# A change to a kernel

A Trainium2 kernel in Tile. Each change is traced through the code before it is run; then its result is given, and at the end why.

## The inputs

From the reference program:

~~~python
D_MODEL = 1024
BATCH = 1
SEQ = 1024
DEPTH = 1
MIX_WIDTH = D_MODEL
HEAD_DIM = 64
NSA_HEADS = 8
NSA_KV_GROUPS = 2
HEADS_PER_GROUP = NSA_HEADS // NSA_KV_GROUPS
NSA_WIDTH = NSA_HEADS * HEAD_DIM
KV_WIDTH = NSA_KV_GROUPS * HEAD_DIM
CONV_WIDTH = MIX_WIDTH - NSA_WIDTH
CONV_GROUPS = CONV_WIDTH // HEAD_DIM
CONV_K = 3
CMP_STRIDE = 16
CMP_BLOCK = 2 * CMP_STRIDE
CMP_HIDDEN = 128
SLC_BLOCK = 64
SLC_TOPK = 8
WINDOW = 256
Q_BLOCK = 64
FORCE_BONUS = 1.0e4
N_BUCKETS = 32
MAX_DISTANCE = 128
MEM_HEADS = 4
MEM_HEAD_DIM = 64
MEM_WIDTH = MEM_HEADS * MEM_HEAD_DIM
MEM_LEN = 256
FFN_HIDDEN = -(-8 * D_MODEL // (3 * 256)) * 256
RMS_EPS = 1e-6
NEG_INF = -1e30
IN_SIZES = (NSA_WIDTH,) + (KV_WIDTH,) * 6 + (3 * NSA_HEADS,) + (CONV_WIDTH,) * 3
IN_WIDTH = sum(IN_SIZES)
IN_SPLITS = tuple(int(s) for s in np.cumsum(IN_SIZES)[:-1])
kernel_name = "hymba_nsa_shortconv_hybrid"
_drawn_inputs = setup_inputs
def setup_inputs(seed: int = 0) -> dict:
    key = jax.random.key(seed)
    ks = jax.random.split(key, 24)
    f32 = jnp.float32
    nrm = lambda k, shape, fan_in: jax.random.normal(k, shape, f32) * fan_in ** -0.5
    gain = lambda k, shape: 1.0 + 0.05 * jax.random.normal(k, shape, f32)
    return {
        "x": jax.random.normal(ks[0], (BATCH, SEQ, D_MODEL), f32),
        "mem": jax.random.normal(ks[1], (BATCH, MEM_LEN, D_MODEL), f32),
        "rel_bias": 0.3 * jax.random.normal(ks[2], (NSA_HEADS, N_BUCKETS), f32),
        "norms": gain(ks[3], (DEPTH, 6, D_MODEL)),
        "mem_norm": gain(ks[4], (DEPTH, D_MODEL)),
        "gn_nsa": gain(ks[5], (DEPTH, NSA_WIDTH)),
        "gn_conv": gain(ks[6], (DEPTH, CONV_WIDTH)),
        "w_in": nrm(ks[7], (DEPTH, D_MODEL, IN_WIDTH), D_MODEL),
        "w_out": nrm(ks[8], (DEPTH, MIX_WIDTH, D_MODEL), MIX_WIDTH),
        "cmp_pe": 0.1 * jax.random.normal(ks[9], (DEPTH, CMP_BLOCK, HEAD_DIM), f32),
        "cmp_k_w1": nrm(ks[10], (DEPTH, CMP_BLOCK * HEAD_DIM, CMP_HIDDEN), CMP_BLOCK * HEAD_DIM),
        "cmp_k_w2": nrm(ks[11], (DEPTH, CMP_HIDDEN, HEAD_DIM), CMP_HIDDEN),
        "cmp_v_w1": nrm(ks[12], (DEPTH, CMP_BLOCK * HEAD_DIM, CMP_HIDDEN), CMP_BLOCK * HEAD_DIM),
        "cmp_v_w2": nrm(ks[13], (DEPTH, CMP_HIDDEN, HEAD_DIM), CMP_HIDDEN),
        "conv_w": nrm(ks[14], (DEPTH, CONV_K, CONV_WIDTH), CONV_K),
        "mem_wq": nrm(ks[15], (DEPTH, D_MODEL, MEM_WIDTH), D_MODEL),
        "mem_wkv": nrm(ks[16], (DEPTH, D_MODEL, 2 * MEM_WIDTH), D_MODEL),
        "mem_wo": nrm(ks[17], (DEPTH, MEM_WIDTH, D_MODEL), MEM_WIDTH),
        "ffn_wg": nrm(ks[18], (DEPTH, D_MODEL, FFN_HIDDEN), D_MODEL),
        "ffn_wu": nrm(ks[19], (DEPTH, D_MODEL, FFN_HIDDEN), D_MODEL),
        "ffn_wd": nrm(ks[20], (DEPTH, FFN_HIDDEN, D_MODEL), FFN_HIDDEN),
    }
def setup_inputs(seed=0):
    import zlib
    import numpy as np
    out = dict(_drawn_inputs(seed))
    spreads = {}
    factors = {}
    for name, (base, spread) in spreads.items():
        noise = np.random.default_rng([zlib.crc32(name.encode()), seed]).standard_normal(out[name].shape)
        drawn = base * np.exp(spread * noise) if base else spread * noise
        out[name] = __import__('jax').numpy.asarray(drawn.astype(out[name].dtype))
    for name, factor in factors.items():
        out[name] = (out[name] * factor).astype(out[name].dtype)
    return out
~~~

## The kernel

This version passes the check below. Parts that the changes do not touch are left out, as marked.

~~~python
from contextlib import ExitStack
import numpy as np
import concourse.bass as bass
import concourse.tile as tile
from concourse import mybir
from concourse._compat import with_exitstack
F32 = mybir.dt.float32
F32R = mybir.dt.float32r
AF = mybir.ActivationFunctionType
OP = mybir.AluOpType
AX = mybir.AxisListType
PSUM = bass.MemoryType.PSUM
DRAM = bass.MemoryType.DRAM
P = 128
D = 1024
S = 1024
NT = S // P
KT = D // P
H = 8
G = 2
DH = 64
NBLK = 16
NEG = -1e30
EPS = 1e-6
FH = 2816
FT = FH // P
MEMN = 256
MH = 4
BUCKET_START = [0, 1, 2, 3, 4, 5, 6, 7, 8, 9, 10, 11, 12, 13, 14, 15, 16, 19, 21, 24, 27, 31,
                35, 40, 46, 52, 59, 67, 77, 87, 99, 113]
C_Q, C_KC, C_VC, C_KS, C_VS, C_KW, C_VW, C_GL, C_CB, C_CC, C_CX = (
    0, 512, 640, 768, 896, 1024, 1152, 1280, 1304, 1816, 2328)
def _bucket(d):
    return int(np.searchsorted(np.asarray(BUCKET_START), d, side="right")) - 1
# ... lines 35 to 56 left out
def hymba_kernel(ctx: ExitStack, tc: tile.TileContext, a, out: bass.AP):
    nc = tc.nc
    V, A, Gp, T, Y = nc.vector, nc.scalar, nc.gpsimd, nc.tensor, nc.sync
    def pool(st, name, bufs=1, side="left", space=None):
        kw = {"space": space} if space is not None else {"side": side}
        if space is not DRAM:
            kw["reuse_waits"] = "tile"
        return st.enter_context(tc.tile_pool(name=name, bufs=bufs, **kw))
    def f(t):
        return t.bitcast(F32)
    def dram(name, shape, dt=F32):
        return dpool.tile(shape, dt, name=name)
    def bcast_rows(ap, n):
        return bass.AP(tensor=ap.tensor, offset=ap.offset, ap=[[0, P], [1, n]])
# ... lines 71 to 74 left out
    ident = const.tile([P, P], F32, name="ident")
    Y.dma_start(ident, a["ident"])
    cols = const.tile([P, 44], F32, name="cols")
    ones = const.tile([P, P], F32, name="ones")
    Gp.memset(ones, 1.0)
    def gain(pl, ap, name):
        t = pl.tile([P, D], F32, name=name, bufs=1)
        Y.dma_start(t, bcast_rows(ap, D))
        return t
    def rsqrt(pl, ssq, n, w, name):
        v = pl.tile([P, w], F32, name=name + "v")
        V.tensor_scalar(v, ssq, -0.5 / n, -0.5 * EPS, op0=OP.mult, op1=OP.add)
        y = pl.tile([P, w], F32, name=name + "y")
# ... lines 88 to 96 left out
    def split(hi, lo, src, lo_eng=None):
        A.activation(hi, src, AF.Copy)
        (lo_eng or V).tensor_tensor(lo, src, f(hi), OP.subtract)
    def mm3(ps, lh, ll, rh, rl, start, stop):
        T.matmul(ps, lh, rh, start=start, stop=False)
        T.matmul(ps, lh, rl, start=False, stop=False)
        T.matmul(ps, ll, rh, start=False, stop=stop)
    def pre_norm(pl, x_t, g_t, n=D):
        junk = pl.tile([P, n], F32, name="h")
        ssq = small.tile([P, 1], F32, name="ssq")
        A.activation(junk, x_t, AF.Square, accum_out=ssq)
        r = rsqrt(small, ssq, n, 1, "pre")
        V.scalar_tensor_tensor(junk, x_t, r, g_t, op0=OP.mult, op1=OP.mult)
        return junk
    def transpose_split(psp, h, hi, lo, tok):
        for c in range(2):
            ps = psp.tile([P, 4, P], F32, name="tr") if psp is not None else bank("t", (P, 4, P))
            for k in range(4):
                T.transpose(ps[:, k, :], h[:, (4 * c + k) * P:(4 * c + k + 1) * P], ident)
            split(hi[:, 4 * c:4 * c + 4, tok], lo[:, 4 * c:4 * c + 4, tok], ps)
    def transpose_copy(psp, h, dst, tok):
        for c in range(2):
            ps = psp.tile([P, 4, P], F32, name="tr") if psp is not None else bank("t", (P, 4, P))
            for k in range(4):
                T.transpose(ps[:, k, :], h[:, (4 * c + k) * P:(4 * c + k + 1) * P], ident)
            A.activation(dst[:, 4 * c:4 * c + 4, tok], ps, AF.Copy)
    def post_norm(pl, ps, x_t, g_t):
        junk = pl.tile([P, D], F32, name="h")
        ssq = small.tile([P, 1], F32, name="ssq")
        A.activation(junk, ps, AF.Square, accum_out=ssq)
        r = rsqrt(small, ssq, D, 1, "post")
        V.scalar_tensor_tensor(junk, ps, r, g_t, op0=OP.mult, op1=OP.mult)
        V.tensor_tensor(x_t, x_t, junk, OP.add)
    def load_w(pl, src, n=P, name="w", kt=KT, lo_eng=None, bufs=None):
        raw = pl.tile([P, kt, n], F32, name=name + "r", bufs=bufs)
        Y.dma_start(raw, src.rearrange("(k p) c -> p k c", p=P))
        hi = pl.tile([P, kt, n], F32R, name=name + "h", bufs=bufs)
        lo = pl.tile([P, kt, n], F32R, name=name + "l", bufs=bufs)
        split(hi, lo, raw, lo_eng or Gp)
        return hi, lo
    w_in, norms = a["w_in"], a["norms"]
    ORD = list(range(NT))
# ... lines 139 to 146 left out
    at = pool(at_stack, "attn_const")
    vst = at.tile([P, NT, 2, G, P], F32R, name="vst")
    gates = at.tile([P, NT, H, 3], F32, name="gates")
    kcst = at.tile([P, G, DH], F32R, name="kcst")
    vcs = at.tile([DH, G, DH], F32, name="vcs")
    ct = at.tile([P, H, 120], F32, name="ct")
    rc = at.tile([P, NT], F32, name="rc")
    addc = at.tile([P, 4, NBLK], F32, name="addc")
# ... lines 155 to 157 left out
    with ExitStack() as st:
        hp = pool(st, "hT", side="right")
        hh = hp.tile([P, KT, S], F32R, name="hh")
        hl = hp.tile([P, KT, S], F32R, name="hl")
        pmm = pool(st, "pmm", bufs=4, space=PSUM)
        ptr = pool(st, "ptr", bufs=2, space=PSUM)
        with ExitStack() as s2:
            xp = pool(s2, "xp", bufs=3, side="right")
            wvp = pool(s2, "wvp", side="right")
            vg = 2 * P + 24
            wvr = wvp.tile([P, KT, vg], F32, name="wvr")
            g0 = gain(wvp, norms[0, 0], "g0")
            xs = []
            for i in range(NT):
                x_t = xp.tile([P, D], F32, name="x")
# ... lines 173 to 180 left out
                if i == 1:
                    wvh = wvp.tile([P, KT, vg], F32R, name="wvh")
                    wvl = wvp.tile([P, KT, vg], F32R, name="wvl")
                    split(wvh, wvl, wvr, Gp)
            cin = wvp.tile([44, P], F32, name="cin")
# ... lines 186 to 190 left out
            ps = ptr.tile([P, 44], F32, name="tr")
            T.transpose(ps, cin, ident[:44, :44])
            V.tensor_copy(cols, ps)
            for i in range(NT):
                tok = slice(i * P, (i + 1) * P)
                ps = pmm.tile([P, vg], F32, name="mm")
# ... lines 197 to 204 left out
            V.reciprocal(gf, gf)
        wst = pool(st, "wst", bufs=2, side="right")
        prep_stack = st.enter_context(ExitStack())
        prp = pool(prep_stack, "prep", side="right")
        prep_q = []
# ... lines 210 to 214 left out
        def prep_step():
            if prep_done:
                Gp.dma_start(*prep_done.pop())
            if prep_live:
                raw, sc, dst = prep_live.pop()
                hl_ = prp.tile([P, 2, D], F32R, name="phl", bufs=2)
# ... lines 221 to 230 left out
            if prep_q:
                src, sc, dst = prep_q.pop(0)
                raw = prp.tile([P, D], F32, name="praw")
                Y.dma_start(raw.rearrange("p (k c) -> p k c", k=KT) if len(src.shape) == 3 else raw, src)
                prep_live.append((raw, sc, dst))
        def proj_t(c0, post):
            wh, wl = load_w(wst, w_in[0, :, c0:c0 + P])
            prep_n[0] += 1
            if prep_n[0] % 2 == 0:
                prep_step()
            pss = [pmm.tile([P, 512], F32, name="mm") for _ in range(2)]
            for k in range(KT):
                for n in range(2):
                    tok = slice(n * 512, (n + 1) * 512)
                    mm3(pss[n], wh[:, k, :], wl[:, k, :], hh[:, k, tok], hl[:, k, tok], k == 0, k == KT - 1)
            for n in range(2):
                post(n, pss[n], slice(n * 512, (n + 1) * 512))
        with ExitStack() as s2:
            cp = pool(s2, "conv", side="right")
            for c in range(4):
                cct = cp.tile([P, S], F32, name="cct")
                u = cp.tile([P, S + 2], F32, name="u")
                y = cp.tile([P, S], F32, name="y")
                oc = cp.tile([P, S], F32, name="oc")
                V.memset(u[:, 0:2], 0.0)
                def post_cc(n, ps, tok):
                    A.activation(cct[:, tok], ps, AF.Copy)
                def post_cx(n, ps, tok):
                    V.tensor_tensor(u[:, n * 512 + 2:n * 512 + 514], ps, cct[:, tok], OP.mult)
                def post_cb(n, ps, tok):
                    V.tensor_tensor(oc[:, tok], ps, y[:, tok], OP.mult)
# ... lines 262 to 268 left out
                ocs = cp.tile([P, 2, S], F32R, name="ocs", bufs=2)
# ... lines 270 to 273 left out
                if c == 0:
                    sqc = prp.tile([P, S], F32, name="sqc")
# ... lines 276 to 279 left out
        def conv_stat():
            ps = ptr.tile([P, NT], F32, name="tr")
            for i in range(NT):
                T.matmul(ps[:, i:i + 1], sqc[:, i * P:(i + 1) * P], ones[:, 0:1], start=True, stop=True)
            V.tensor_copy(rc, rsqrt(prp, ps, 512, NT, "gc"))
        with ExitStack() as s2:
            cp = pool(s2, "cmp", side="right")
            peT = cols[:, 28:44]
            w2k = cp.tile([P, 2, DH], F32, name="w2k")
            w2v = cp.tile([P, DH], F32, name="w2v")
# ... lines 290 to 293 left out
            def cmp_proj(kind, c0, w1n):
                w1 = cp.tile([P, 16, P], F32, name="w1")
                Y.dma_start(w1, a[w1n][0].rearrange("(c q) e -> q c e", q=P))
                xc = cp.tile([P, G, S + 32], F32, name="xc")
# ... lines 298 to 300 left out
                def post_x(n, ps, tok):
                    for g in range(G):
                        A.activation(xc[0:64, g, tok], ps[g * 64:(g + 1) * 64, :], AF.Copy)
                        lo = 1 if n == 0 else 0
                        V.tensor_copy(xc[64:P, g, n * 512 - 1 + lo:n * 512 + 511], ps[g * 64:(g + 1) * 64, lo:])
                proj_t(c0, post_x)
                st_c[kind] = (w1, xc)
            def cmp_hidden(kind):
                w1, xc = st_c[kind]
                ph = ptr.tile([P, G, 65], F32, name="tr")
# ... lines 311 to 314 left out
                pb = cp.tile([P, 1], F32, name="pb")
                V.tensor_copy(pb, ph[:, 0, 64:65])
                hx = cp.tile([P, G, 64], F32, name="hx")
                ht = cp.tile([P, G, 64], F32, name="ht")
# ... lines 319 to 327 left out
            def cmp_out(kind):
                hx = st_c[kind]
                if kind == "k":
                    pk = ptr.tile([P, G, 64], F32, name="tr")
# ... lines 332 to 336 left out
                else:
                    pk = ptr.tile([DH, G, DH], F32, name="tr")
# ... lines 339 to 341 left out
            def proj_q(c):
                g = c // 2
                rg = slice(g * 64, g * 64 + 64)
                qt = cp.tile([P, 2, S], F32R, name="qt")
                ql = cp.tile([P, 2, S], F32R, name="ql")
                def post_q(n, ps, tok):
                    for j in range(2):
                        r, o = slice(j * 64, j * 64 + 64), slice(64 - j * 64, P - j * 64)
                        A.activation(qt[r, j, tok], ps[r, :], AF.Copy, scale=0.125)
                        A.activation(qt[o, j, tok], ps[r, :], AF.Copy, scale=0.125)
                        V.scalar_tensor_tensor(ql[rg, j, tok], ps[r, :], 0.125, f(qt[r, j, tok]),
                                               op0=OP.mult, op1=OP.subtract)
# ... lines 354 to 356 left out
            rb = cp.tile([H, 32], F32, name="rb")
            Y.dma_start(rb, a["rel_bias"])
            oh = cp.tile([33, 512], F32, name="oh")
            Y.dma_start(oh, a["oh"])
            ohc = cp.tile([33, 16, P], F32, name="ohc")
            Y.dma_start(ohc.rearrange("p m q -> p (m q)"), a["ohc"])
            rbs = cp.tile([H, 32], F32, name="rbs")
            V.tensor_scalar(rbs, rb, rb[:, 31:32], None, op0=OP.subtract)
            rbT = cp.tile([33, H], F32, name="rbT")
            V.memset(rbT[32:33, :], NEG)
            rbB = cp.tile([33, H, P], F32, name="rbB")
            def tables():
                ps = ptr.tile([32, H], F32, name="tr")
# ... lines 370 to 372 left out
                ps = ptr.tile([P, 16, H], F32, name="tr")
# ... lines 374 to 378 left out
                for h in range(H):
                    ps = ptr.tile([P, 512], F32, name="tr")
                    T.matmul(ps, rbB[:, h, :], oh, start=True, stop=True)
                    tb = cp.tile([P, 512], F32, name="tb", bufs=2)
# ... lines 383 to 393 left out
            gm = prp.tile([P, D], F32, name="praw")
            Y.dma_start(gm, bcast_rows(a["mem_norm"][0], D))
            mx, mh = (prp.tile([P, 2, D], F32, name="phl", bufs=2) for _ in range(2))
# ... lines 397 to 401 left out
            for i in range(2):
                ssq = small.tile([P, 1], F32, name="ssq")
# ... lines 404 to 408 left out
        kst = {br: kp.tile([P, G, S], F32R, name="k" + br) for br in ("s", "w")}
        ap1 = pool(at_stack, "ap1")
        wb = ap1.tile([P, H, 384], F32, name="wb")
        Y.dma_start(wb, bass.AP(tensor=tab_d.tensor, offset=tab_d.offset + 127,
                                ap=[[511, P], [P * 512, H], [1, 384]]))
        zb = ap1.tile([P, NBLK], F32, name="zb")
        Gp.memset(zb, 0.0)
        def proj_k(br, c0):
            def post_k(n, ps, tok):
                for g in range(G):
                    r, o = slice(g * 64, g * 64 + 64), slice(64 - g * 64, P - g * 64)
                    split(kst[br][r, g, tok], kst[br][o, g, tok], ps[r, :])
            proj_t(c0, post_k)
        with ExitStack() as s2:
            mk = pool(s2, "mkv", side="right", bufs=2)
            wkv = a["mem_wkv"]
            mth = mk.tile([P, KT, MEMN], F32R, name="mth", bufs=1)
            mtl = mk.tile([P, KT, MEMN], F32R, name="mtl", bufs=1)
            wvh = mk.tile([P, KT, MEMN], F32R, name="wvh", bufs=1)
            wvl = mk.tile([P, KT, MEMN], F32R, name="wvl", bufs=1)
            kk = mk.tile([P, 2, MH, MEMN], F32R, name="kk", bufs=1)
            raw = prp.tile([P, KT, MEMN], F32, name="phl", bufs=2)
# ... lines 431 to 435 left out
            for c in range(2):
                wh, wl = load_w(wst, wkv[0, :, c * P:(c + 1) * P])
                ps = pmm.tile([P, MEMN], F32, name="mm")
# ... lines 439 to 446 left out
            for mt in range(2):
                m = slice(mt * P, (mt + 1) * P)
                ps = pmm.tile([P, MH, DH], F32, name="mm")
# ... lines 450 to 452 left out
                vv = mk.tile([P, MH, P], F32R, name="vv", bufs=1)
# ... lines 454 to 461 left out
    gn = mp.tile([P, NT], F32, name="gn", bufs=1)
    def big_tile():
        return big.tile([P, 4, 512], F32, name="big")
    wos = {}
    def load_wo(k):
        wos[k] = t = big_tile().bitcast(F32R)
        for n in range(2):
            raw = ap2.tile([P, 512], F32, name="wraw")
            Y.dma_start(raw, a["w_out"][0, k * P:(k + 1) * P, n * 512:(n + 1) * 512])
            if k >= 4:
                split(t[:, n, :], t[:, 2 + n, :], raw, Gp)
            else:
                col = cols[:, 12 + k:13 + k]
                A.activation(t[:, n, :], raw, AF.Copy, scale=col)
                V.scalar_tensor_tensor(t[:, 2 + n, :], raw, col, f(t[:, n, :]), op0=OP.mult, op1=OP.subtract)
    ap2 = pool(at_stack, "ap2", bufs=2)
    with ExitStack() as st:
        ap3 = pool(st, "ap3", bufs=3, side="right")
        pss = pool(st, "pss", bufs=3, space=PSUM)
        pst = pool(st, "pst", bufs=3, space=PSUM)
        psf = pool(st, "psf", bufs=1, space=PSUM)
        pso = pool(st, "pso", bufs=1, space=PSUM)
        def cmp_stage(i):
            qi = ap2.tile([P, H + 4, P], F32R, name="qi")
            Gp.dma_start(qi, q_d[:, :, i * P:(i + 1) * P])
            pg2 = [pss.tile([P, 4, DH], F32, name="s") for _ in range(G)]
# ... lines 488 to 492 left out
            pc = ap2.tile([P, H, DH], F32, name="pc")
            nm = ap2.tile([P, H], F32, name="cnm")
            sm = ap2.tile([P, H], F32, name="csm")
# ... lines 496 to 506 left out
            if i >= 4:
                ph = ap2.tile([P, G, DH], F32, name="ph")
                V.tensor_reduce(ph, pc.rearrange("p (g j) n -> p g n j", g=G), axis=AX.X, op=OP.add)
                sc = ap2.tile([P, G, NBLK], F32, name="sc")
# ... lines 511 to 515 left out
                mb = ap2.tile([P, G, NBLK], F32, name="mb")
                m8 = ap2.tile([P, G, 8], F32, name="m8")
# ... lines 518 to 523 left out
        def near_stage(i, g, mb):
            if mb is None:
                return None
            nt = ap2.tile([P, 4, 4, 64], F32, name="nt")
            Gp.tensor_tensor(nt, wb[:, 4 * g:4 * g + 4, P:384].rearrange("p h (b e) -> p h b e", e=64),
                             mb[:, g, 2 * i - 2:2 * i + 2].unsqueeze(1).unsqueeze(3).broadcast_to([P, 4, 4, 64]),
                             OP.add)
            return nt
        def soft_stage(i, h0, qi, mb, nt):
            g = h0 // 4
            W = (i + 1) * P
            nl = max(0, i - 1) * P
            w0 = max(0, i - 2)
            WW = (i + 1 - w0) * P
            psel = ap3.tile([P, 2, S], F32, name="psel")
            pwin = ap3.tile([P, 2, 384], F32, name="pwin")
            nm = ap3.tile([P, 2, 2], F32, name="nm")
            sm = ap3.tile([P, 2, 2], F32, name="sm")
            far_b = mb[:, g, :] if mb is not None else zb
            gr = slice(g * 64, g * 64 + 64)
            def qk(br, h, c0, w):
                ps = pss.tile([P, 512], F32, name="s")
                T.matmul(ps[:, :w], qi[:, h, :], kst[br][:, g, c0:c0 + w], start=True, stop=False)
                T.matmul(ps[:, :w], qi[gr, H + h % 4, :], kst[br][gr, g, c0:c0 + w], start=False, stop=True)
                return ps
# ... lines 549 to 557 left out
                def ttr(dst, src, tab):
                    nonlocal first
                    V.tensor_tensor_reduce(out=dst, in0=src, in1=tab, scale=-1.0,
                                           scalar=1e20 if first else nm[:, 0, j:j + 1],
                                           op0=OP.add, op1=OP.min, accum_out=nm[:, 0, j:j + 1])
                    first = False
# ... lines 564 to 589 left out
        def pv_stage(i, h0, pc, psel, pwin, w0):
            g = h0 // 4
            po = pso.tile([P, 2, P], F32, name="o")
            pof = po.rearrange("p h q -> p (h q)")
            ps = pst.tile([DH, 2, P], F32, name="t")
            for j in range(2):
                T.transpose(ps[:, j, :], pc[:, h0 + j, :], ident)
            ptc = ap3.tile([DH, 2, P], F32, name="ptc")
            A.activation(ptc, ps, AF.Copy)
            units = [(pwin, 1, kt, kt - w0) for kt in range(w0, i + 1)] + [(psel, 0, kt, kt) for kt in range(i + 1)]
            for u in range(0, len(units), 2):
                pair = units[u:u + 2]
                n = len(pair)
                ps = pst.tile([P, 2, 2, P], F32, name="t")
# ... lines 604 to 606 left out
                th = ap3.tile([P, 2, 2, P], F32R, name="pth")
                tl = ap3.tile([P, 2, 2, P], F32R, name="ptl")
# ... lines 609 to 616 left out
            if h0 == 0:
                ons[i] = ap2.tile([P, 4, P], F32, name="on")
            tmp = ap2.tile([64, 2, P], F32, name="otmp", bufs=1)
# ... lines 620 to 628 left out
        SKEW = 2
        FILL = [4, 6, 8, 10, 13, 16, 16, 16, 16]
        def run_soft(n):
            if n >= len(tasks):
                return
            i, h0 = tasks[n]
            g = h0 // 4
            qi, pc, mb = cmps[i]
            if h0 % 4 == 0:
                nts[i, g] = near_stage(i, g, mb)
            soft[n] = soft_stage(i, h0, qi, mb, nts[i, g])
            nx = ORD.index(i) + 1
            if h0 == 2 and nx < NT:
                cmps[ORD[nx]] = cmp_stage(ORD[nx])
        oct_ = {}
        def fill(m):
# ... lines 645 to 647 left out
            if n == 0:
                mhl = ap2.tile([P, 2, 4, P], F32R, name="mhl", bufs=1)
# ... lines 650 to 653 left out
            ps = psf.tile([P, 512], F32, name="f")
# ... lines 655 to 657 left out
            stg = ap2.tile([P, 512], F32, name="stg", bufs=1)
# ... lines 659 to 666 left out
        for n, (i, h0) in enumerate(tasks):
            run_soft(n + SKEW)
            pv_stage(i, h0, cmps[i][1], *soft.pop(n))
            if h0 == H - 2:
                sq = ap2.tile([P, 4, P], F32, name="sq", bufs=1)
                A.activation(sq, ons[i], AF.Square)
                pn = psf.tile([P, 1], F32, name="f")
# ... lines 674 to 683 left out
    HALF = [slice(ORD[4 * n] // 4 * 512, ORD[4 * n] // 4 * 512 + 512) for n in range(2)]
# ... lines 685 to 691 left out
    BK = {"p": 2, "t": 2, "s": 2, "o": 2}
    pm = pool(early, "psm", bufs=2, space=PSUM)
    def bank(tag, shape=(P, 512)):
        return pm.tile(list(shape), F32, name=tag, bufs=BK[tag])
    wm = [lb.tile([P, 2, D], F32R, name=f"wm{k}") for k in range(2)]
    g3 = lb.tile([P, D], F32, name="g3")
    g4 = lb.tile([P, D], F32, name="g4")
    wq = [em.tile([P, 2, KT, P], F32R, name=f"wq{c}") for c in range(2)]
    g1 = em.tile([P, D], F32, name="g1")
    kmh = lt.tile([P, MH, MEMN], F32R, name="kmh", bufs=1)
    kml = lt.tile([P, MH, MEMN], F32R, name="kml", bufs=1)
    vm = lt.tile([P, 2, MH, P], F32R, name="vm", bufs=1)
    h3 = {}
    ld, mrg, prj, hs, h2, qms, prs, oms, pws, h4, r2 = ({} for _ in range(11))
    def tok_of(n):
        return slice(ORD[n] * P, (ORD[n] + 1) * P)
    def u_consts():
        for c in range(2):
            Gp.dma_start(wq[c].rearrange("p x k c -> p x (k c)"), wq_d[c])
        for t, src in ((kmh, km_d[:, 0]), (kml, km_d[:, 1]), (vm, vm_d), (wm[0], wm_d[0]), (wm[1], wm_d[1])):
            Gp.dma_start(t, src)
        Y.dma_start(g3, bcast_rows(norms[0, 3], D))
        Y.dma_start(g4, bcast_rows(norms[0, 4], D))
    def u_load(n):
        on = mp.tile([P, 4, P], F32, name="on")
        Y.dma_start(on, on_d[ORD[n]])
        pt = em.tile([P, D], F32, name="pt", bufs=2)
        Y.dma_start(pt, pc_d[ORD[n]])
        x_t = lb.tile([P, D], F32, name="x", bufs=3)
        Y.dma_start(x_t, a["x"][0, tok_of(n), :])
        ld[n] = on, pt, x_t
    def u_merge(n):
        on = ld[n][0]
        mh = mp.tile([P, 4, P], F32R, name="mh")
        ml = mp.tile([P, 4, P], F32R, name="ml")
        split(mh, ml, on)
        mrg[n] = mh, ml
    def u_proj(n):
        mh, ml = mrg.pop(n)
        prj[n] = [bank("p") for _ in range(2)]
        for c in range(2):
            for k in range(4):
                w = wos[k]
                mm3(prj[n][c], mh[:, k, :], ml[:, k, :], w[:, c, :], w[:, 2 + c, :], k == 0, k == 3)
    def norm(x_t, junk):
        ssq = small.tile([P, 1], F32, name="ssq")
        A.activation(junk, x_t, AF.Square, accum_out=ssq)
        return rsqrt(small, ssq, D, 1, "rn")
    def u_post(n):
        _, pt, x_t = ld.pop(n)
        y = lb.tile([P, D], F32, name="h", bufs=1)
# ... lines 743 to 752 left out
        ssq = small.tile([P, 1], F32, name="ssq")
        A.activation(y, x_t, AF.Square, accum_out=ssq)
        r2[n] = rsqrt(lb, ssq, D, 1, f"q{n}")
    def u_h2(n):
        g, t = divmod(n, 2)
        if t == 0:
            h2[g] = (em.tile([P, KT, 2 * P], F32R, name="h2h"), em.tile([P, KT, 2 * P], F32R, name="h2l"))
        transpose_split(None, hs.pop(n), *h2[g], slice(t * P, (t + 1) * P))
    def u_q(g):
# ... lines 762 to 766 left out
        qm = lt.tile([P, MH, 2 * P], F32R, name="qm", bufs=1)
# ... lines 768 to 774 left out
    def u_soft(n):
        g, t = divmod(n, 2)
        qm, tok = qms[g], slice(t * P, (t + 1) * P)
        nm = small.tile([P, MH], F32, name="mnm")
        sm = small.tile([P, MH], F32, name="msm")
        pr = lt.tile([P, MH, MEMN], F32, name="pr", bufs=3)
        for h0 in range(0, MH, 2):
# ... lines 782 to 787 left out
            for j in range(2):
                h = h0 + j
                A.activation(pr[:, h, :], ps[:, j, :], AF.Exp, bias=nm[:, h:h + 1], scale=r2[n],
                             accum_out=sm[:, h:h + 1])
        V.reciprocal(sm, sm)
        for h in range(MH):
            (V if h % 2 else Gp).tensor_scalar(pr[:, h, :], pr[:, h, :], sm[:, h:h + 1], 1.0,
                                               op0=OP.mult, op1=OP.mult)
        prs[n] = pr
    def u_pv(g, hp):
        if hp == 0:
            oms[g] = lt.tile([P, 2, 2 * P], F32, name="om", bufs=1)
        om = oms[g]
        po = bank("o", (P, 2, 2 * P))
        for j in range(2):
            h = 2 * hp + j
            pt = bank("t", (P, 2, 2, P))
            for mt in range(2):
                for t in range(2):
                    T.transpose(pt[:, mt, t, :], prs[2 * g + t][:, h, mt * P:(mt + 1) * P], ident)
            th = lt.tile([P, 2, 2 * P], F32R, name="pth")
            tl = lt.tile([P, 2, 2 * P], F32R, name="ptl")
            split(th.rearrange("p m q -> p (m q)"), tl.rearrange("p m q -> p (m q)"),
                  pt.rearrange("p m t q -> p (m t q)"))
            for mt in range(2):
                T.matmul(po[:, j, :], vm[:, mt, h, :], th[:, mt, :], start=mt == 0, stop=False)
                T.matmul(po[:, j, :], vm[:, mt, h, :], tl[:, mt, :], start=False, stop=mt == 1)
        tmp = lt.tile([64, 2, 2 * P], F32, name="otmp", bufs=1)
        A.activation(tmp, po[64:P], AF.Copy)
        for j in range(2):
            V.tensor_tensor(om[j * 64:j * 64 + 64, hp, :], po[0:64, j, :], tmp[:, j, :], OP.add)
        if hp == 1:
            omh = lb.tile([P, 2, 2 * P], F32R, name="omh")
            oml = lb.tile([P, 2, 2 * P], F32R, name="oml")
            split(omh, oml, om)
            oms[g] = (omh, oml)
    def u_out(n):
        g, t = divmod(n, 2)
        loc = slice(t * P, (t + 1) * P)
        omh, oml = oms[g]
        x_t = lb.tile([P, D], F32, name="xr", bufs=2)
        Y.dma_start(x_t, x1_d[tok_of(n), :])
        ps = [bank("o") for _ in range(2)]
        for c in range(2):
            for k in range(2):
                cc = slice(c * 512, (c + 1) * 512)
                mm3(ps[c], omh[:, k, loc], oml[:, k, loc], wm[k][:, 0, cc], wm[k][:, 1, cc], k == 0, k == 1)
        pws[n] = ps, x_t
    def u_fin(n):
        ps, x_t = pws.pop(n)
        y = lb.tile([P, D], F32, name="h2", bufs=2)
        ssq = small.tile([P, 2], F32, name="ssq2")
        for c in range(2):
            A.activation(y[:, c * 512:c * 512 + 512], ps[c], AF.Square, accum_out=ssq[:, c:c + 1])
        V.tensor_tensor(ssq[:, 0:1], ssq[:, 0:1], ssq[:, 1:2], OP.add)
        r = rsqrt(small, ssq[:, 0:1], D, 1, "rn")
        for c in range(2):
            cc = slice(c * 512, c * 512 + 512)
            V.scalar_tensor_tensor(y[:, cc], ps[c], r, g3[:, cc], op0=OP.mult, op1=OP.mult)
        V.tensor_tensor(x_t[:, 0:640], x_t[:, 0:640], y[:, 0:640], OP.add)
        Gp.tensor_tensor(x_t[:, 640:D], x_t[:, 640:D], y[:, 640:D], OP.add)
        Y.dma_start(x2_d[tok_of(n), :], x_t)
        r = norm(x_t, y)
        V.scalar_tensor_tensor(y, x_t, r, g4, op0=OP.mult, op1=OP.mult)
        h4[n] = y
    def u_h3(n):
        half, t = divmod(n, 4)
        if t == 0:
            h3[half] = [big_tile(), big_tile()]
        y = h4.pop(n)
        for c in range(2):
            ps = bank("t", (P, 4, P))
            for k in range(4):
                T.transpose(ps[:, k, :], y[:, (4 * c + k) * P:(4 * c + k + 1) * P], ident)
            A.activation(h3[half][c][:, :, t * P:(t + 1) * P], ps, AF.Copy)
    units = {"L": u_load, "M": u_merge, "P": u_proj, "N": u_post, "X": u_h2, "Q": u_q, "S": u_soft,
             "V": lambda m: u_pv(*divmod(m, 2)), "O": u_out, "F": u_fin, "Z": u_h3}
    def run(text):
        for w in text.split():
            units[w[0]](int(w[1:]))
    Y.dma_start(g1, bcast_rows(norms[0, 1], D))
    def front(g):
        for n in (2 * g, 2 * g + 1):
            run(f"L{n} M{n} P{n} N{n}")
    def query(g):
        run(f"X{2 * g} X{2 * g + 1} Q{g}")
    front(0)
    u_consts()
    query(0)
    run("S0 S1")
    front(1)
    run("V0 V1")
    query(1)
    for g in range(4):
        a_, b_ = 2 * g, 2 * g + 1
        c_, d_ = a_ + 2, b_ + 2
        if g < 2:
            front(g + 2)
        if g < 3:
            run(f"S{c_} S{d_}")
        run(f"O{a_} F{a_} O{b_} F{b_}")
        if g < 2:
            query(g + 2)
        if g < 3:
            run(f"V{c_} V{d_}")
        run(f"Z{a_} Z{b_}")
    early.close()
    mp_stack.close()
    HF = FT // 2
    pg = pool(ctx, "pg", bufs=8, space=PSUM)
    hid_d = [dram(f"hid_d{j}", [P, S]) for j in range(FT)]
    ta, tb = HALF
    with ExitStack() as st:
        ffs = pool(st, "ffs", bufs=5, side="right")
        bp = pool(st, "ffb")
        sp1 = pool(st, "ffo", bufs=2)
        bop = {}
        def put_b(nm, src, eng):
            hi, lo = (big_tile().bitcast(F32R) if nm + x in ("T1l", "T3l", "T4l", "B22l") else
                      bp.tile([P, 4, 512], F32R, name=nm + x) for x in "hl")
            for k in range(4):
                split(hi[:, k, :], lo[:, k, :], src[:, k, :], eng)
            bop[nm] = hi, lo
        (a0, a1), (b0, b1) = h3[0], h3[1]
        put_b("B11", a0, V)
        put_b("B21", a1, V)
        def build_t():
            hi = bp.tile([P, 4, 512], F32R, name="T2h")
            lo = bp.tile([P, 4, 512], F32R, name="T2l")
            for k in range(4):
                x0, x1, x2, x3 = a0[:, k, :], b0[:, k, :], a1[:, k, :], b1[:, k, :]
                V.tensor_tensor(x0, x1, x0, OP.subtract)
                tmp = ffs.tile([P, 512], F32, name="raw", bufs=10)
                V.tensor_tensor(tmp, x3, x0, OP.subtract)
                split(hi[:, k, :], lo[:, k, :], tmp, V)
                Gp.tensor_tensor(x1, x3, x1, OP.subtract)
                Gp.tensor_tensor(x2, x2, tmp, OP.subtract)
            bop["T2"] = hi, lo
            put_b("T3", b0, V)
            put_b("T1", a0, V)
            put_b("B22", b1, V)
            put_b("T4", a1, V)
        def ff_prod(src, nm, eng):
            ps = pg.tile([P, 512], F32, name="m")
            hi = ffs.tile([P, 4, P], F32R, name="ah")
            lo = ffs.tile([P, 4, P], F32R, name="al")
            split(hi, lo, src, eng)
            bh, bl = bop[nm]
            for k in range(4):
                mm3(ps, hi[:, k, :], lo[:, k, :], bh[:, k, :], bl[:, k, :], k == 0, k == 3)
            return ps
        GU = (("g", "ffn_wg"), ("u", "ffn_wu"))
        for j in range(HF):
            t, raw = {}, {}
            s1 = sp1.tile([P, S], F32, name="sg", bufs=3)
            s2 = sp1.tile([P, S], F32, name="sg", bufs=3)
            for w, wn in GU:
                for q, (c, k0) in {"11": (j, 0), "12": (j, 4), "21": (j + HF, 0), "22": (j + HF, 4)}.items():
                    r = ffs.tile([P, 4, P], F32, name="raw", bufs=10)
                    Y.dma_start(r, a[wn][0, k0 * P:(k0 + 4) * P, c * P:(c + 1) * P].rearrange("(k p) c -> p k c", p=P))
                    raw[w, q] = r
            def put(w, dst, src0, src1):
                if w == "g":
                    V.tensor_tensor(dst, src0, src1, OP.add)
                    A.activation(dst, dst, AF.Silu)
                else:
                    tmp = sp1.tile([P, 512], F32, name="tmp")
                    V.tensor_tensor(tmp, src0, src1, OP.add)
                    Gp.tensor_tensor(dst, dst, tmp, OP.mult)
            for w, _ in GU:
                m = ff_prod(raw[w, "11"], "B11", V)
                t[w, 1] = sp1.tile([P, 512], F32, name="t1")
                A.activation(t[w, 1], m, AF.Copy)
            for w, _ in GU:
                put(w, s1[:, ta], ff_prod(raw[w, "12"], "B21", Gp), t[w, 1])
            if j == 0:
                build_t()
                pre = [big_tile() for _ in range(2)]
                for n in range(8):
                    Y.dma_start(pre[n // 4][:, n % 4, :], a["ffn_wd"][0, n * P:(n + 1) * P, 0:512])
                late = pool(st, "ffl", bufs=2)
            for w, _ in GU:
                s3 = late.tile([P, 4, P], F32, name="s3")
                t[w, "s3"] = s3
                Gp.tensor_tensor(s3, raw[w, "11"], raw[w, "21"], OP.subtract)
                Gp.tensor_tensor(raw[w, "21"], raw[w, "21"], raw[w, "22"], OP.add)
                Gp.tensor_tensor(raw[w, "11"], raw[w, "21"], raw[w, "11"], OP.subtract)
            for w, _ in GU:
                m = ff_prod(raw[w, "11"], "T2", V)
                V.tensor_tensor(t[w, 1], t[w, 1], m, OP.add)
                Gp.tensor_tensor(raw[w, "12"], raw[w, "12"], raw[w, "11"], OP.subtract)
            for w, _ in GU:
                m = ff_prod(t[w, "s3"], "T3", V)
                t[w, 3] = late.tile([P, 512], F32, name="t3")
                V.tensor_tensor(t[w, 3], t[w, 1], m, OP.add)
            for w, _ in GU:
                m = ff_prod(raw[w, "21"], "T1", V)
                put(w, s2[:, tb], m, t[w, 3])
                V.tensor_tensor(t[w, 1], t[w, 1], m, OP.add)
            for w, _ in GU:
                put(w, s2[:, ta], ff_prod(raw[w, "22"], "T4", V), t[w, 3])
            for w, _ in GU:
                put(w, s1[:, tb], ff_prod(raw[w, "12"], "B22", V), t[w, 1])
            Y.dma_start(hid_d[j], s1)
            Y.dma_start(hid_d[j + HF], s2)
    A.preload_act_table_set("natural_log_exp_and_others")
    with ExitStack() as st:
        qp = pool(st, "dq", bufs=26, side="right")
        sp = pool(st, "ds", bufs=3)
        q2 = pool(st, "dr", bufs=30)
        spare = []
        def quad4():
            if not spare:
                t = big_tile()
                spare.extend(t[:, n, :] for n in range(4))
            return spare.pop(0)
        add, sub = OP.add, OP.subtract
        lo, hi = slice(0, 512), slice(512, D)
        def quad(pl=qp):
            return quad4() if pl is big else pl.tile([P, 512], F32, name="q")
        def load_a(f0, c, pl=qp):
            r = []
            for j in range(HF):
                r.append(quad(pl))
                Y.dma_start(r[-1], hid_d[f0 + j][:, c])
            return r
        def load_b(f0, c, pl=qp):
            r = []
            for j in range(HF):
                r.append(quad(pl))
                Y.dma_start(r[-1], a["ffn_wd"][0, (f0 + j) * P:(f0 + j + 1) * P, c])
            return r
        def d_prod(fa, fb, rows=range(4)):
            ps = {p: pg.tile([P, 512], F32, name="m") for p in rows}
            cols_ = slice(rows[0] * P, (rows[-1] + 1) * P)
            for j in range(HF):
                ah = sp.tile([P, 512], F32R, name="ah")
                al = sp.tile([P, 512], F32R, name="al")
                split(ah[:, cols_], al[:, cols_], fa(j, cols_))
                bh = sp.tile([P, 512], F32R, name="bh")
                bl = sp.tile([P, 512], F32R, name="bl")
                split(bh, bl, fb(j, lo))
                for p in rows:
                    c = slice(p * P, (p + 1) * P)
                    mm3(ps[p], ah[:, c], al[:, c], bh, bl, j == 0, j == HF - 1)
            return ps
        def comb(x, y, op, out=None, eng=Gp):
            def g(j, c):
                o = sp.tile([P, 512], F32, name="cb") if out is None else out[j]
                eng.tensor_tensor(o[:, c], x[j][:, c], y[j][:, c], op)
                return o[:, c]
            return g
        def plain(x):
            return lambda j, c: x[j][:, c]
        def emit(x, ps, dst):
            for p in range(4):
                V.tensor_tensor(dst[p], x[p], ps[p], add)
        b11, a11 = [pre[n // 4][:, n % 4, :] for n in range(8)], []
        for j in range(HF):
            if j >= 8:
                b11.append(quad(big))
                Y.dma_start(b11[j], a["ffn_wd"][0, j * P:(j + 1) * P, lo])
            a11.append(quad(big))
            Y.dma_start(a11[j], hid_d[j][:, HALF[0]])
        m = d_prod(plain(a11), plain(b11))
        t1 = [quad() for _ in range(4)]
        for p in range(4):
            A.activation(t1[p], m[p], AF.Copy)
        b21, a12 = load_b(HF, lo), load_a(HF, HALF[0])
        m = d_prod(plain(a12), plain(b21))
        c11 = [quad(q2) for _ in range(4)]
        emit(t1, m, c11)
        b12, a21, b22 = load_b(0, hi, q2), load_a(0, HALF[1]), load_b(HF, hi)
        m = d_prod(comb(a11, a21, sub, eng=V), comb(b22, b12, sub, out=b12))
        t3 = [quad(q2) for _ in range(4)]
        for p in range(4):
            A.activation(t3[p], m[p], AF.Copy)
        a22 = load_a(HF, HALF[1], q2)
        def s2(j, _):
            V.tensor_tensor(a21[j], a21[j], a22[j], add)
            V.tensor_tensor(a11[j], a21[j], a11[j], sub)
            return a11[j]
        m = d_prod(s2, comb(b12, b11, add, out=b12))
        b21 = load_b(HF, lo)
        for p in range(4):
            V.tensor_tensor(t1[p], t1[p], m[p], add)
            V.tensor_tensor(t3[p], t3[p], t1[p], add)
        m = d_prod(plain(a21), comb(b22, b12, sub))
        c22 = [quad() for _ in range(4)]
        emit(t3, m, c22)
        emit(t1, m, t1)
        a12 = load_a(HF, HALF[0], q2)
        m = d_prod(plain(a22), comb(b21, b12, sub, out=b21))
        emit(t3, m, t3)
        g5 = [quad(q2), quad(q2)]
        for n, c in enumerate((lo, hi)):
            Y.dma_start(g5[n], bcast_rows(norms[0, 5][c], 512))
        def finish(t0, p, parts, m=None):
            row = slice(t0 + p * P, t0 + (p + 1) * P)
            ssq = small.tile([P, 2], F32, name="ssq2")
            jk = sp.tile([P, 512], F32, name="cb")
            xs = []
            for n, c in enumerate((lo, hi)):
                xs.append(quad())
                Y.dma_start(xs[n], x2_d[row, c])
                if n == 1 and m is not None:
                    V.tensor_tensor(parts[1][p], parts[1][p], m, add)
                A.activation(jk, parts[n][p], AF.Square, accum_out=ssq[:, n:n + 1])
                Gp.tensor_tensor(parts[n][p], parts[n][p], g5[n], OP.mult)
            V.tensor_tensor(ssq[:, 0:1], ssq[:, 0:1], ssq[:, 1:2], add)
            r = rsqrt(small, ssq[:, 0:1], D, 1, "fin")
            for n, c in enumerate((lo, hi)):
                V.scalar_tensor_tensor(xs[n], parts[n][p], r, xs[n], op0=OP.mult, op1=add)
                Y.dma_start(out[0, row, c], xs[n])
        for p in range(4):
            finish(HALF[1].start, p, (t3, c22))
        for pr in ((0, 1), (2, 3)):
            m = d_prod(comb(a12, a11, sub), plain(b22), pr)
            for p in pr:
                finish(HALF[0].start, p, (c11, t1), m[p])
_INS = ['x', 'mem', 'rel_bias', 'norms', 'mem_norm', 'gn_nsa', 'gn_conv', 'w_in', 'w_out', 'cmp_pe',
        'cmp_k_w1', 'cmp_k_w2', 'cmp_v_w1', 'cmp_v_w2', 'conv_w', 'mem_wq', 'mem_wkv', 'mem_wo',
        'ffn_wg', 'ffn_wu', 'ffn_wd']
def kernel(**inputs):
    import concourse.bacc as _bacc
    import concourse.tile as _tile
    from concourse.bass_utils import run_bass_kernel_spmd as _run
    nc = _bacc.Bacc("TRN2", target_bir_lowering=False, num_devices=1)
    arrays, args = {}, {}
    data = {name: np.ascontiguousarray(inputs[name]) for name in _INS}
    data.update(shape_constants())
    for name, v in data.items():
        arrays[f"in_{name}_dram"] = v
        args[name] = nc.dram_tensor(f"in_{name}_dram", v.shape, mybir.dt.from_np(v.dtype), kind="ExternalInput").ap()
    o = nc.dram_tensor("out_0_dram", (1, S, D), F32, kind="ExternalOutput").ap()
    with _tile.TileContext(nc, schedule_with_timeline_sim=True) as tc:
        hymba_kernel(tc, args, o)
    r = _run(nc, [arrays], core_ids=[0])
    return r.results[0]["out_0_dram"]
~~~

## The check

Each version is built for the chip and then run in the instruction-level simulator with its race detector on. The run must end, and the outputs must be finite and agree with the reference within bounds. A version can fail by a data race, a semaphore race, a deadlock, NaN or inf, wrong values, a read of memory that it has not written, or a refusal by the build. The simulator fills memory that was never written with NaN and refuses most reads of bytes that still belong to an earlier tile. Tile gives a tile its slot at its first write; tiles of one tag take their slots in the order in which the code first writes them, while other ready work may be reordered; a deadlock over slots is found when the kernel is built.

## Change 1, to the kernel above

~~~diff
--- before.py
+++ after.py
@@ -994,7 +994,7 @@
     with ExitStack() as st:
         qp = pool(st, "dq", bufs=26, side="right")
         sp = pool(st, "ds", bufs=3)
-        q2 = pool(st, "dr", bufs=30)
+        q2 = pool(st, "dr", bufs=29)
         spare = []
         def quad4():
             if not spare:
@@ -1085,7 +1085,7 @@
         def finish(t0, p, parts, m=None):
             row = slice(t0 + p * P, t0 + (p + 1) * P)
             ssq = small.tile([P, 2], F32, name="ssq2")
-            jk = sp.tile([P, 512], F32, name="cb")
+            jk = sp.tile([P, 512], F32, name="jk", bufs=2)
             xs = []
             for n, c in enumerate((lo, hi)):
                 xs.append(quad())
@@ -1099,12 +1099,12 @@
             for n, c in enumerate((lo, hi)):
                 V.scalar_tensor_tensor(xs[n], parts[n][p], r, xs[n], op0=OP.mult, op1=add)
                 Y.dma_start(out[0, row, c], xs[n])
+        m = d_prod(comb(a12, a11, sub), plain(b22), (0, 1))
         for p in range(4):
             finish(HALF[1].start, p, (t3, c22))
-        for pr in ((0, 1), (2, 3)):
-            m = d_prod(comb(a12, a11, sub), plain(b22), pr)
-            for p in pr:
-                finish(HALF[0].start, p, (c11, t1), m[p])
+        m.update(d_prod(comb(a12, a11, sub), plain(b22), (2, 3)))
+        for p in range(4):
+            finish(HALF[0].start, p, (c11, t1), m[p])
 _INS = ['x', 'mem', 'rel_bias', 'norms', 'mem_norm', 'gn_nsa', 'gn_conv', 'w_in', 'w_out', 'cmp_pe',
         'cmp_k_w1', 'cmp_k_w2', 'cmp_v_w1', 'cmp_v_w2', 'conv_w', 'mem_wq', 'mem_wkv', 'mem_wo',
         'ffn_wg', 'ffn_wu', 'ffn_wd']
~~~

### Trace

1. Hunks in order.
 - `q2 = pool(st, "dr", bufs=29)`: tag "q" of pool "dr" falls from 30 slots to 29. Each slot is 512 × 4 = 2048 bytes per partition.
 - `jk = sp.tile([P, 512], F32, name="jk", bufs=2)`: the scratch of `finish` leaves tag "cb" (3 slots) for a new tag with 2 slots.
 - The tail: rows (0, 1) of the last product come before the four HALF[1] finishes, rows (2, 3) after them, and the results are merged with `m.update`.

2. Space. Two "jk" slots add 4096 bytes and one "q" slot leaves, so net growth is 2048 bytes per partition. The total cannot be formed, since pools in left-out lines also stay open. Growth is small.

3. Scratch `jk`. Is it written before any read? `A.activation(jk, parts[n][p], AF.Square, accum_out=...)` writes it whole, in SBUF, and nothing reads it. The only data used is `ssq`. Two slots serve eight calls in turn, each free after its second activation. Closed by that line.

4. Tail PSUM. `ps = {p: pg.tile(...) for p in rows}` takes 2 of 8 banks for (0, 1) and 2 more for (2, 3). The product before them held 4, read by `emit(t3, m, t3)`. The sum is 4 + 2 + 2 = 8, so nothing has to wait. `m` is rebound to the first dictionary and extended with keys 2 and 3, so `m[p]` exists for p = 0..3. Each group starts at j == 0 and stops at j == 10 in its own bank. Closed.

5. Tail reads. The HALF[1] finishes use `t3` and `c22`, which the last product does not touch. `finish` writes `parts[1][p]` (t1) only for HALF[0], after m[p]. The values are unchanged.

6. Count of "dr" first writes, in code order, with HF = 2816 / 128 / 2 = 11: c11 takes 4, `b12` by `load_b(0, hi, q2)` takes 11, t3 takes 4, and `a22 = load_a(HF, HALF[1], q2)` takes 11. The sum is 30. The old pool held all of them; with 29, `a22[10]` needs a slot given back by an earlier tile. Which can go first?

7. Last uses of the 29.
 - c11 is read in `finish(HALF[0].start, p, (c11, t1), m[p])`, at the end.
 - t3 is read in the HALF[1] finishes, after products that use a22.
 - b12[j] is last read by `comb(b21, b12, sub, out=b21)` in the product with `plain(a22)`.
 - a22[0..9] are last read by `plain(a22)` in that same product.
 
 The earliest candidate is b12[0], freed by the Gp subtraction of b12[0] from the second b21[0]. Could that subtraction be pulled ahead, since other ready work may be reordered?

8. It needs the second `b21 = load_b(HF, lo)`, in pool "dq" with 26 slots. Holders at that point are t1 (4), a21 (11) and b22 (11), which is 26. The first b21 and a12 have already given their 22 slots to a21 and b22. So b21[0] needs one of the holders to end.
 - b22 is still read by `plain(b22)` in the last product.
 - t1 is live to the last `finish`.
 - a21[0] is last read by `split(ah[:, cols_], al[:, cols_], fa(j, cols_))` in `d_prod(plain(a21), comb(b22, b12, sub))`.

9. That split writes `ah`, tag "ah", 3 slots, first-written in code order. Ahead of it stand the eleven `ah` tiles of `d_prod(s2, ...)`. Trips 0 to 9 run: `s2(0)` reads a21[0], a22[0] and a11[0], all present, and trip 5 likewise. Trip 10 executes `V.tensor_tensor(a21[j], a21[j], a22[j], add)` with j = 10, and the split of a11[10] follows it. It needs a22[10], so the eleventh `ah` is not written, and the next product's `ah` for a21[0] may not pass it.

10. The loop closes: a22[10] waits for a "dr" slot, at the earliest b12[0]; b12[0] waits for the subtraction that reads the second b21[0]; b21[0] waits for a "dq" slot, at the earliest a21[0]; a21[0] waits for an `ah` tile behind s2's trip 10; that trip waits for a22[10]. Is there a way out through a22[0] instead? Its last read also writes an `ah` tile, later still. Through c11 or t3? Both lie beyond that product. Reordering of ready work does not help, since each edge is a data need or a slot order.

11. Weighing. The scratch tag, banks and dictionary are sound. The lost slot breaks a count that was exact at 30, and on every schedule the waits form a cycle. A deadlock over slots is found at build, before any value is computed. A space refusal over 2048 bytes is only a small possibility. The forecast is a deadlock.

Verdict before the run: it deadlocks (chance of passing: 4 in 100).

### Result

The version deadlocked.

~~~text
DeadlockException: Deadlock detected!
Tile q_12648 (needed by I-12649, InstDMACopy from kernel.py::1018) is waiting for a slot of tag 'q' (without tag= or offset=, a tile's tag is its name) of pool 'dq' (bufs=26); all of that tag's slots are held by q_11754, q_11755, q_11756, q_11757, q_12060, q_12062, q_12064, q_12066, q_12068, q_12070, q_12072, q_12074, q_12076, q_12078, q_12080, q_12082, q_12084, q_12086, q_12088, q_12090, q_12092, q_12094, q_12096, q_12098, q_12100, q_12102.
Tile q_12389 (needed by I-12390, InstDMACopy from kernel.py::1012) is waiting for a slot of tag 'q' (without tag= or offset=, a tile's tag is its name) of pool 'dr' (bufs=29); all of that tag's slots are held by q_12030, q_12031, q_12032, q_12033, q_12038, q_12040, q_12042, q_12044, q_12046, q_12048, q_12050, q_12052, q_12054, q_12056, q_12058, q_12361, q_12362, q_12363, q_12364, q_12369, q_12371, q_12373, q_12375, q_12377, q_12379, q_12381, q_12383, q_12385, q_12387.
Tile bh_12730 (needed by I-12734, InstActivation from kernel.py::98) is waiting for a slot of tag 'bh' (without tag= or offset=, a tile's tag is its name) of pool 'ds' (bufs=3); all of that tag's slots are held by bh_12631, bh_12686, bh_12708.
Tile cb_12798 (needed by I-12799, InstTensorTensor from kernel.py::1037) is waiting for a slot of tag 'cb' (without tag= or offset=, a tile's tag is its name) of pool 'ds' (bufs=3); all of that tag's slots are held by cb_12732, cb_12754, cb_12776.
If the tiles on a line above must be live at the same time, raise bufs= for their tag or give some of them another tag.
  line 1123, in kernel: with _tile.TileContext(nc, schedule_with_timeline_sim=True) as tc:
~~~

## Trying a fix

Steps 6 to 10 found this cycle: q_12389, waiting in 'dr' (bufs=29), is a22[10]; q_12648, waiting in 'dq' (bufs=26), is the second b21[0]. Thirty tiles need room. Two unused quads in `spare` can hold c11 tiles, also paying for jk.

~~~diff
--- before.py
+++ after.py
@@ -995,5 +995,5 @@
         qp = pool(st, "dq", bufs=26, side="right")
         sp = pool(st, "ds", bufs=3)
-        q2 = pool(st, "dr", bufs=29)
+        q2 = pool(st, "dr", bufs=28)
         spare = []
         def quad4():
@@ -1056,5 +1056,5 @@
         b21, a12 = load_b(HF, lo), load_a(HF, HALF[0])
         m = d_prod(plain(a12), plain(b21))
-        c11 = [quad(q2) for _ in range(4)]
+        c11 = [quad(q2), quad(q2), quad(big), quad(big)]
         emit(t1, m, c11)
         b12, a21, b22 = load_b(0, hi, q2), load_a(0, HALF[1]), load_b(HF, hi)
~~~

b11 and a11 pop 14 of the 16 quads of four big tiles, so both new quads open no fifth. "dr" needs 2 + 11 + 4 + 11 = 28. Later a12 and g5 reuse slots that b12 and a22 give back. With two "jk" slots, the bytes equal the passing kernel's. The remaining risk is a hidden wait in the reordered tail, which seems small. Chance of passing: 90 in 100.

The patched version passed the check.

The run confirms that the waits no longer close and that both "jk" slots and the reordered tail pass the check; the patched version was not run on a chip. The patch cures the fault for the check. It adds no wait and keeps the tail, but leaves "dr" exact at 28 and holds the last two `spare` quads until the final `finish` calls. The pool `big` is opened in lines left out, and the pass shows that its quads stay usable to the end. No run tested either hunk of the patch alone.

## Why change 1 failed

The deciding rule is stated with the check: a tile gets its slot at its first write, and tiles of one tag are first written in code order. A tile whose slot can be freed only by work that needs that same tile therefore never gets one, and reordering of ready work cannot help. Before the change, the exact count of 30 protected these lines: `a22` got its last slot without waiting for any earlier tile.

On a chip. The build stops while the instructions are being ordered, so no program exists and nothing reaches a chip.

The trace in hindsight. The forecast was right. Step 6 decided it, and steps 7 to 10 closed the cycle through both pools. The `ah` order of step 9 is not printed in the message, but bh_12631 still being held agrees with it.

Step 4 is false in "so nothing has to wait": the products with `plain(a21)` and `plain(a22)` take 4 + 4 of the 8 banks, so rows (0, 1) wait for earlier banks to be read by their emits. This does no harm.

Step 5 holds for t1, but it leaves out that `Gp.tensor_tensor(parts[n][p], parts[n][p], g5[n], OP.mult)` writes both parts in every `finish`; nothing reads their old values afterwards.

The patched version also shows that a smaller `bufs` can pass the check once fewer tiles are placed in the tag.

To carry over. When a change cuts `bufs` of a tag that holds several long-lived arrays, count the tiles live together at the fullest point, then follow the earliest release to see whether it depends on the tile that is waiting, other pools included.
